# A change to a kernel

A Trainium2 kernel in Tile. Each change is traced through the code before it is run; then its result is given, and at the end why.

## The inputs

From the reference program:

~~~python
D_MODEL = 2048
BATCH = 1
SEQ = 256
DEPTH = 2
N_EVEN = (DEPTH + 1) // 2
N_ODD = DEPTH // 2
SB_HEADS = 8
SB_HEAD_DIM = 128
SB_WIDTH = SB_HEADS * SB_HEAD_DIM
SB_BLOCK = 128
GLA_HEADS = 8
GLA_DK = 64
GLA_DV = 128
GLA_K_WIDTH = GLA_HEADS * GLA_DK
GLA_V_WIDTH = GLA_HEADS * GLA_DV
GLA_GATE_RANK = 16
GLA_GATE_TAU = 16.0
GLA_CHUNK = 64
IN_SPLITS = [SB_WIDTH, 2 * SB_WIDTH, 3 * SB_WIDTH,
             3 * SB_WIDTH + GLA_K_WIDTH,
             3 * SB_WIDTH + 2 * GLA_K_WIDTH,
             3 * SB_WIDTH + 2 * GLA_K_WIDTH + GLA_V_WIDTH,
             3 * SB_WIDTH + 2 * GLA_K_WIDTH + 2 * GLA_V_WIDTH]
IN_WIDTH = 3 * SB_WIDTH + 2 * GLA_K_WIDTH + 2 * GLA_V_WIDTH + GLA_GATE_RANK
MIX_WIDTH = SB_WIDTH + GLA_V_WIDTH
S5_GROUP = 16
S5_GROUPS = D_MODEL // S5_GROUP
S5_STATE = 64
S5_DT_MIN = 1e-3
S5_DT_MAX = 1e-1
D_FF = ((8 * D_MODEL + 3 * 256 - 1) // (3 * 256)) * 256
NORM_EPS = 1e-6
kernel_name = "hybrid_stickbreak_gla_s5_trunk"
~~~

The reference program's inputs, by name, type and shape:

~~~text
x: float32 [1, 256, 2048]
norm_gains: float32 [2, 4, 2048]
w_in: float32 [1, 2048, 6160]
w_gate_up: float32 [1, 16, 512]
b_gate: float32 [1, 512]
gla_norm_gain: float32 [1, 1024]
w_out: float32 [1, 2048, 2048]
s5_lambda_re: float32 [1, 128, 64]
s5_lambda_im: float32 [1, 128, 64]
s5_log_step: float32 [1, 128]
s5_b_re: float32 [1, 128, 64, 16]
s5_b_im: float32 [1, 128, 64, 16]
s5_c_re: float32 [1, 128, 16, 64]
s5_c_im: float32 [1, 128, 16, 64]
s5_d: float32 [1, 2048]
w_glu: float32 [1, 2048, 4096]
w_ffn_in: float32 [2, 2048, 11264]
w_ffn_out: float32 [2, 5632, 2048]
~~~

## The kernel

This version passes the check below. Parts that the changes do not touch are left out, as marked.

~~~python
from contextlib import ExitStack
import numpy as np
import concourse.bass as bass
import concourse.tile as tile
from concourse import mybir
F32 = mybir.dt.float32
F32R = mybir.dt.float32r
I32 = mybir.dt.int32
AF = mybir.ActivationFunctionType
ALU = mybir.AluOpType
AX = mybir.AxisListType
PSUM = bass.MemoryType.PSUM
DRAM = bass.MemoryType.DRAM
# ... lines 14 to 28 left out
C_ID, C_TRI, C_SB, C_ONE, C_PAR = 0, 128, 256, 384, 640
C_M16 = C_PAR + 2
C_W = C_M16 + 16
# ... lines 32 to 37 left out
        self.real, self.least, self.fixed, self.per, self.ns = real, least, fixed, per, 0.0
# ... lines 39 to 51 left out
class Stream:
# ... lines 53 to 71 left out
    def part(self, tag, name, dt=F32R):
        return self.pool.tile([128, 2, 512], dt, tag=tag, name=name, bufs=self.part_bufs)
# ... lines 74 to 107 left out
        got, self.split[self.used] = self.split[self.used], None
        self.used += 1
        return got
class Kern:
# ... lines 112 to 117 left out
    def pump(self):
# ... lines 119 to 121 left out
        for _ in range(len(self.bg)):
# ... lines 123 to 132 left out
            if g is not None:
                self.bg.append(g)
    def step(self):
        self.urgent = [g for g in self.urgent if next(g, self) is not self]
    def products(self, ps, acts, tb, u, part):
        hi, lo = part
# ... lines 139 to 145 left out
    def linear(self, blocks, acts, evac, opening=None, mid=None, hooks=None, spare=None):
        nc, ws = self.nc, self.ws
        units = len(acts) // 2
        G = 4
        for bi, nb in enumerate(blocks):
            closing = mid is not None and bi == len(blocks) - 1
            pt = self.plin([128, 2, 512])
            ps = [pt[:, 0, :], self.pbig([128, 512]) if closing else pt[:, 1, :]]
            def mm(tb, uu, part):
                self.products(ps[tb], acts, tb, uu, part)
# ... lines 156 to 193 left out
    def pairwise(self, blocks, acts, evac, hooks):
        ws = self.ws
        pt = [self.plin([128, 2, 512]) for _ in blocks]
        n, units = 0, len(acts) // 2
        for c in range(0, units, 2):
            for nb, p in zip(blocks, pt):
                for u in (c, c + 1):
# ... lines 201 to 204 left out
                    part = ws.next(self.ahead)
                    for tb in range(2):
                        self.products(p[:, tb, :], acts, tb, u, part)
# ... lines 208 to 213 left out
    def uid(self):
        self._n = getattr(self, "_n", 0) + 1
        return self._n
    def rstds(self, sums, width=D, between=None):
        nc = self.nc
        vs = [self.pool.tile([128, 4], F32, tag="rs", name=f"rs{self.uid()}", bufs=6) for _ in sums]
        cols = [[v[:, i:i + 1] for i in range(4)] for v in vs]
        for ss, (s, q, r, t) in zip(sums, cols):
            nc.vector.tensor_reduce(s, ss, axis=AX.X, op=ALU.add)
        for s, q, r, t in cols:
            nc.scalar.activation(q, s, AF.Sqrt, scale=1.0 / width, bias=self.eps)
# ... lines 225 to 237 left out
    def split_to(self, hi, lo, src, scale=None):
        nc = self.nc
        if scale is None:
            nc.scalar.copy(hi, src)
            nc.vector.tensor_sub(lo, src, hi.bitcast(F32))
        else:
            nc.scalar.activation(hi, src, AF.Identity, scale=scale)
            nc.vector.scalar_tensor_tensor(lo, src, scale, hi.bitcast(F32), op0=ALU.mult, op1=ALU.subtract)
    def new_x(self):
        self.xh = self.pool.tile([128, 16, 256], F32R, tag="XH", name=f"xh{self.uid()}")
        self.xl = self.pool.tile([128, 16, 256], F32R, tag="XL", name=f"xl{self.uid()}")
    def gcol(self, layer, n):
        return (layer * 4 + n) * 16
    def turn(self, tb, k4, gcol):
        p = self.pbig([128, 4, 128])
# ... lines 253 to 255 left out
        self.turned(p, 4 * k4, slice(tb * 128, (tb + 1) * 128), gcol)
    def turned(self, p, k0, tok, gcol):
        nc = self.nc
        g = [self.gT[:, gcol + k0 + j:gcol + k0 + j + 1] for j in range(4)]
        for j in range(4):
            nc.scalar.activation(self.xh[:, k0 + j, tok], p[:, j, :], AF.Identity, scale=g[j])
# ... lines 262 to 264 left out
    def plin(self, shape):
        return self.psum.tile(shape, F32, tag="lin", name=f"lin{self.uid()}", bufs=2)
    def pbig(self, shape):
        return self.psum.tile(shape, F32, tag="big", name=f"big{self.uid()}", bufs=2)
    def post(self, layer, which, final=False, hold=()):
        nc, pool = self.nc, self.pool
        gb = pool.tile([128, D], F32, tag="T8", name=f"gb{self.uid()}", bufs=3)
        nc.gpsimd.dma_start(gb, self.io["norm_gains"][layer, which:which + 1, :].to_broadcast([128, D]))
        yg = [pool.tile([128, D], F32, tag="T8", name=f"yg{self.uid()}", bufs=3) for _ in range(2)]
        ss = [pool.tile([128, 4], F32, tag="ss", name=f"ss{self.uid()}", bufs=4) for _ in range(2)]
        self.hss = [pool.tile([128, 4], F32, tag="hss", name=f"hss{self.uid()}", bufs=4) for _ in range(2)]
        def evac(nb, tb, ps):
            c = slice(nb * 512, (nb + 1) * 512)
# ... lines 278 to 282 left out
        def close(tb, r=None):
            if r is None:
                (r,) = self.rstds([ss[tb]])
            def update(nb):
                c = slice(nb * 512, (nb + 1) * 512)
                h, y = self.h[tb][:, c], yg[tb][:, c]
                if final and tb == 0 and nb == 3:
                    nc.scalar.activation(y, y, AF.Identity, scale=r)
# ... lines 291 to 295 left out
            for nb in range(4):
                if tb == 0 and nb in hold:
                    self.rest.append(lambda nb=nb: update(nb))
# ... lines 299 to 302 left out
    def junk(self):
        return self.pool.tile([128, 512], F32, tag="junk", name=f"junk{self.uid()}", bufs=1)
# ... lines 305 to 308 left out
        io, ws = self.io, self.ws
# ... lines 310 to 329 left out
        io, ws = self.io, self.ws
# ... lines 331 to 336 left out
    def ffn(self, layer, final, mid, enter):
        nc, tc = self.nc, self.tc
        with ExitStack() as stack:
# ... lines 340 to 342 left out
            def opening(mm):
# ... lines 344 to 349 left out
                parts.append(ws.next(2))
                mm(0, 1, parts[1])
                self.close(1, *self.rstds([self.yss[1]], between=lambda: ws.fill(ws.used + 2)))
                for j in (2, 3):
                    parts.append(ws.next(1))
# ... lines 355 to 362 left out
                fp = stack.enter_context(tc.tile_pool(name=f"ffn{layer}", bufs=1))
# ... lines 364 to 368 left out
            def turn_a(a, k):
                yield
                p = self.pbig([128, 2, 4, 128])
# ... lines 372 to 377 left out
            for part, (a0, a1) in enumerate(self.PARTS):
                def evac_in(nb, tb, ps, a0=a0):
                    j, w = nb
                    if w == 0:
                        if tb == 0:
                            while self.urgent:
                                self.step()
                            at[0] = fp.tile([128, 2, 512], F32, tag="a", name=f"a{self.uid()}", bufs=1)
                        nc.scalar.activation(at[0][:, tb, :], ps, AF.Silu, scale=rs[tb])
# ... lines 387 to 389 left out
                    if tb == 1:
                        self.urgent.append(turn_a(at[0], 4 * (j - a0)))
                self.linear([(j, w) for j in range(a0, a1) for w in range(2)], self.acts_x(), evac_in,
                            opening=opening if part == 0 else None, hooks={4.5: lambda: self.squares(0), 5.5: lambda: self.squares(1), 6.5: stats} if part == 0 else None)
                acts = [(ah[:, k, :], al[:, k, :]) for k in range(4 * (a1 - a0))]
                if part == 2:
                    self.got["in"] = True
                    if layer == 0:
                        self.ws.limit = self.glu_chunk
                if part == 0:
                    evac, close, yg, gb, ss = self.post(layer, 3, final, (2,) if final else (2, 3))
                    self.yg = yg
                def evac_out(nb, tb, ps, part=part):
                    y = yg[tb][:, nb * 512:(nb + 1) * 512]
                    if part == 0:
                        nc.scalar.copy(y, ps)
                        return
                    nc.vector.tensor_add(y, ps, y)
                    if part == 2:
                        nc.scalar.activation(self.junk(), y, AF.Square, accum_out=ss[tb][:, nb:nb + 1])
                        while self.rest:
                            self.rest.pop(0)()
                        gain = lambda: nc.vector.tensor_mul(y, y, gb[:, nb * 512:(nb + 1) * 512])
                        if final and nb == 3 and tb == 1:
                            self.rest.append(gain)
# ... lines 415 to 418 left out
                self.linear(range(4), acts, evac_out, mid=mid if part == 2 else None)
    def build(self):
        nc, tc, io = self.nc, self.tc, self.io
        with tc.tile_pool(name="main", bufs=1) as pool, \
                tc.tile_pool(name="psum", bufs=2, space=PSUM) as psum, \
                tc.tile_pool(name="dram", bufs=1, space=DRAM) as dram, \
                tc.manual_schedule():
            self.pool, self.psum, self.dram = pool, psum, dram
# ... lines 427 to 429 left out
            def enter():
                self.pools.close()
                self.sp = self.pools.enter_context(tc.tile_pool(name="s5a", bufs=1))
                self.got = {}
                self.budget = 700.0
                self.bg.append(self.s5_prep())
# ... lines 436 to 441 left out
            self.close(1, *self.rstds([self.yss[1]], between=self.rest.pop()))
    def start(self):
# ... lines 444 to 446 left out
        self.ws = Stream(nc, pool, 3, 5)
        self.plan()
        self.sel = pool.tile([128, C_W - C_PAR], F32, name="sel")
# ... lines 450 to 460 left out
        nc.sync.dma_start(self.sel, io["consts"][:, C_PAR:])
# ... lines 462 to 464 left out
        self.hss = [pool.tile([128, 4], F32, tag="hss", name=f"hss_{tb}", bufs=4) for tb in range(2)]
    IN_ORDER = (3072, 3584, 4096, 4608, 5120, 5632, 0, 1024, 2048, 512, 1536, 2560)
    def t4(self, shape, what, dt=F32):
        return self.mp.tile(shape, dt, tag="T4", name=f"{what}{self.uid()}", bufs=6)
    def layer0(self):
        nc, tc, pool, io = self.nc, self.tc, self.pool, self.io
        nc.scalar.preload_act_table(AF.Sqrt)
        mp = self.pools.enter_context(tc.tile_pool(name="mix0", bufs=1))
# ... lines 473 to 477 left out
        self.S = mp.tile([128, 3, 8, 128], F32, tag="S", name="S")
# ... lines 479 to 482 left out
        self.got = {}
        rs, sc = [None, None], [None, None]
        def turn4(k4):
            p = self.pbig([128, 4, 256])
# ... lines 487 to 490 left out
            if k4 == 0:
                q = self.pbig([128, 128])
# ... lines 493 to 495 left out
            self.turned(p, 4 * k4, slice(0, 256), 0)
# ... lines 497 to 504 left out
        def evac(n0, tb, ps):
            scale = rs[tb]
            if n0 in (3072,):
                scale = sc[tb][:, 0:1]
            elif n0 in (0, 512):
                scale = sc[tb][:, 1:2]
            if n0 in (5120, 5632):
                return self.gla_gate(n0, tb, ps, scale)
            if n0 in (4096, 4608):
                dst = self.gv[:, tb, n0 - 4096:n0 - 3584]
            else:
                if tb == 0:
                    self.got["open"] = self.t4([128, 2, 512], f"tok{n0}_")
                dst = self.got["open"][:, tb, :]
            nc.scalar.activation(dst, ps, AF.Identity, scale=scale)
            if tb == 1:
                self.got[n0] = self.got.get("open")
        self.gv = pool.tile([128, 2, 1024], F32, tag="T8", name="gv", bufs=3)
        self.sr = pool.tile([128, 2, 1024], F32, tag="T8", name="sr", bufs=3)
# ... lines 524 to 533 left out
        self.linear(range(2, 4), acts, evac, mid=lambda: self.turn(0, 0, self.gcol(0, 2)),
                    spare=lambda: [[self.t4([128, 2, 512], "hl", F32R) for _ in range(2)] for _ in range(3)])
    def acts_x(self):
        return [(self.xh[:, k, :], self.xl[:, k, :]) for k in range(16)]
    def run_until(self, key):
        while key not in self.got:
            assert self.bg
            self.pump()
    def need(self, *keys):
        while not all(k in self.got for k in keys):
            yield
    def feat(self, src, dst):
        yield
        nc = self.nc
        p = self.pbig([128, 2, 4, 128])
# ... lines 549 to 552 left out
        nc.vector.tensor_copy(dst.rearrange("p k (b t) -> p b k t", b=2), p)
    def softplus_neg_abs(self, dst, src):
        nc = self.nc
        nc.scalar.activation(dst, src, AF.Abs)
        nc.scalar.activation(dst, dst, AF.Exp, scale=-1.0)
        nc.scalar.activation(dst, dst, AF.Ln, bias=1.0)
    def gla_gate(self, n0, tb, ps, rs):
        nc = self.nc
        n = n0 - 5120
        if "grow" not in self.got:
            g = self.got["grow"] = self.t4([128, 1024], "grow")
            nc.gpsimd.dma_start(g, self.io["gla_norm_gain"].to_broadcast([128, 1024]))
        x = self.sr[:, tb, n:n + 512]
        nc.scalar.activation(x, ps, AF.Silu, scale=rs)
        nc.vector.tensor_mul(x, x, self.got["grow"][:, n:n + 512])
        if tb == 1:
            nc.scalar.preload_act_table_set(EXPSET)
            self.got[n0] = True
    def gla(self, rs):
# ... lines 572 to 585 left out
        nc.scalar.copy(self.msk, mf)
# ... lines 587 to 593 left out
        p = self.pbig([128, 512])
# ... lines 595 to 599 left out
        p2 = self.pbig([128, 512])
# ... lines 601 to 604 left out
        nc.scalar.copy(lr[:, 0, :], p[0:16, 0:256])
# ... lines 606 to 608 left out
        p = self.pbig([128, 4, 256])
# ... lines 610 to 612 left out
        for f in range(4):
            nc.scalar.activation(z[:, f, :], p[:, f, :], AF.Identity, bias=bg[:, f:f + 1])
# ... lines 615 to 619 left out
        one = self.ones
        for f in range(4):
            for tb in range(2):
                c = slice(tb * 128, (tb + 1) * 128)
# ... lines 624 to 627 left out
        q = self.got.pop(3072)
# ... lines 629 to 631 left out
        k = self.got.pop(3584)
        yield from self.feat(k, kT)
        self.got["qk"] = True
        yield
        S = [self.S[:, i] for i in range(3)]
        def products(out, la, ra, sa, ta, put):
            p = self.pbig([128, 8, 128])
            for f in range(4):
                for par in range(2):
                    pr = slice(par * 64, par * 64 + 64)
                    nc.tensor.matmul(p[:, 4 * par + f, :], lhsT=la[pr, f, sa:sa + 128], rhs=ra[pr, f, ta:ta + 128], start=True, stop=True)
            yield
            put(out, p)
        d = mp.tile([128, 2, 8], F32, name="qk")
        nc.vector.tensor_mul(q, q, k)
        nc.vector.tensor_reduce(d, q.rearrange("t b (h x) -> t b h x", h=8), axis=AX.X, op=ALU.add)
# ... lines 648 to 654 left out
        mix = self.got.pop(256)
        yield from products(S[1], mix, mix, 0, 128, lambda o, p: nc.vector.tensor_copy(o, p))
        for li, b in enumerate((64, 32, 16, 8, 4, 2, 1)):
            yield from self.need(2 * b + 1)
            mix = self.got.pop(2 * b + 1)
# ... lines 660 to 664 left out
            p = self.pbig([128, 4, 2, 128])
# ... lines 666 to 674 left out
        o = pool.tile([128, 2, 1024], F32, tag="T8", name="go", bufs=3)
        oss = mp.tile([128, 16], F32, name="oss")
        for tb in range(2):
            p = self.pbig([128, 8, 128])
# ... lines 679 to 682 left out
            nc.scalar.copy(o[:, tb, :].rearrange("p (h d) -> p h d", h=8), p)
# ... lines 684 to 686 left out
            nc.vector.tensor_reduce(oss[:, tb * 8:tb * 8 + 8], sq, axis=AX.X, op=ALU.add)
        self.got["scores"] = True
# ... lines 689 to 701 left out
        self.got.pop("grow")
        for tb in range(2):
# ... lines 704 to 708 left out
            p = self.pbig([128, 8, 128])
# ... lines 710 to 712 left out
            tok = slice(tb * 128, (tb + 1) * 128)
            self.split_to(self.og[:, 0, :, tok], self.og[:, 1, :, tok], p)
        self.got["gla"] = True
    def gla_levels(self):
# ... lines 717 to 722 left out
        a, b = slice(0, 128), slice(128, 256)
        nc.vector.tensor_sub(de[:, :, a], cum[:, :, a], cum[:, :, 127:128].to_broadcast([128, 4, 128]))
        nc.scalar.activation(de[:, :, b], cum[:, :, b], AF.Exp, scale=tau)
        yield
        nc.scalar.activation(de[:, :, a], de[:, :, a], AF.Exp, scale=-tau)
# ... lines 728 to 730 left out
        self.got[256] = mix
        yield
        for i, b in enumerate((64, 32, 16, 8, 4, 2, 1)):
            def view(t):
                return t.rearrange("p f (n w) -> p (f n) w", w=2 * b)
            while sum(1 for k in self.got if k in (256, 129, 65, 33, 17, 9, 5, 3)) > 1:
# ... lines 737 to 740 left out
            nb = vc.shape[1]
            nc.vector.tensor_sub(vd, vc, vc[:, :, b - 1:b].to_broadcast([128, nb, 2 * b]))
            yield
            nc.scalar.activation(vd[:, :, 0:b], vd[:, :, 0:b], AF.Exp, scale=-tau)
            nc.scalar.activation(vd[:, :, b:], vd[:, :, b:], AF.Exp, scale=tau)
            yield
            for par in range(2):
                pr = slice(64 * par, 64 * par + 64)
                out = qd[pr, :, :, 64 * par:64 * par + 64].rearrange("d f t (n b) -> d (f t) n b", b=b)
                x, y = (v[pr, :, b:].rearrange("d (f n) b -> d f n b", f=8) for v in (vd, vq))
                nc.vector.tensor_mul(out, x, y)
            nc.vector.tensor_mul(vd[:, :, 0:b], vd[:, :, 0:b], vk[:, :, 0:b])
            self.got[2 * b + 1] = (de, qd)
            yield
    def sb_group(self, g):
# ... lines 756 to 760 left out
        yield from self.feat(self.got.pop(g * 512), qT)
        yield from self.need(1024 + g * 512)
        kT = self.t4([128, 4, 256], "skT")
        yield from self.feat(self.got.pop(1024 + g * 512), kT)
        yield
        mask = self.cst[:, C_SB - C_TRI:C_SB - C_TRI + 384].unsqueeze(1).to_broadcast([128, 2, 384])
        tri, one = self.cst[:, 0:128], self.ones
        W = []
        for pair in range(2):
            z = self.t4([128, 2, 384], "sz")
            l = self.t4([128, 2, 384], "sl")
            p = self.pbig([128, 2, 512])
# ... lines 773 to 777 left out
            nc.scalar.copy(z, p[:, :, 0:384])
# ... lines 779 to 784 left out
            p = self.pbig([128, 2, 512])
# ... lines 786 to 795 left out
            W.append(z)
        yield from self.need(2048 + g * 512)
        v = self.got.pop(2048 + g * 512)
        yield from self.need("scores")
        if self.os is None:
            self.os = mp.tile([128, 2, 8, 256], F32R, tag="S", name="os")
        p = self.pbig([128, 4, 256])
# ... lines 803 to 805 left out
            nc.tensor.matmul(p[:, i, 128:256], lhsT=v[:, 1, i * 128:(i + 1) * 128], rhs=z[:, 256:384], start=False, stop=True)
        yield
        self.split_to(self.os[:, 0, 4 * g:4 * g + 4, :], self.os[:, 1, 4 * g:4 * g + 4, :], p)
        self.got[f"sb{g}"] = True
    def s5_prep(self):
        nc, sp, io = self.nc, self.sp, self.io
# ... lines 812 to 821 stand in the diff
            return sp.tile(shape, F32, tag="pw", name=f"{what}{self.uid()}", bufs=4)
        sm = st("sm").rearrange("p (s n) -> p s n", n=64)
        sl = [sm[:, i, :] for i in range(32)]
        lre, lim, dt = sl[0], sl[1], sl[2][:, 0:1]
        dma(lre, io["s5_lambda_re"][0])
        dma(lim, io["s5_lambda_im"][0])
        dma(sl[3][:, 0:1], io["s5_log_step"].rearrange("o g -> g o"))
# ... lines 829 to 835 stand in the diff
            V.tensor_scalar(r, x, -87.3, 88.0, op0=ALU.max, op1=ALU.min)
            V.tensor_scalar(k, r, LOG2E, MAGIC, op0=mul, op1=add)
            V.tensor_scalar_add(k, k, -MAGIC)
            V.scalar_tensor_tensor(r, k, -LN2[0], r, op0=mul, op1=add)
            yield True
            V.scalar_tensor_tensor(r, k, -LN2[1], r, op0=mul, op1=add)
# ... lines 842 to 856 left out
        V.tensor_scalar(k, th, 0.6366197723675814, MAGIC, op0=mul, op1=add)
# ... lines 858 to 866 left out
        V.scalar_tensor_tensor(sn, sn, 1.0, r, op0=add, op1=mul)
# ... lines 868 to 874 left out
        V.tensor_scalar(m, k, 0.25, MAGIC, op0=mul, op1=add)
# ... lines 876 to 890 left out
        L = [[lam[:, ri, :, mm] for mm in range(9)] for ri in range(2)]
# ... lines 892 to 921 left out
        w = pw([128, 2, 2, 64], "lam8")
        for ri in range(2):
            V.tensor_copy(w[:, ri], L[ri][8].unsqueeze(1).to_broadcast([128, 2, 64]))
        drow = pw([16, 128], "drow")
        dma(drow, io["s5_d"].rearrange("o (k c) -> (o k) c", c=128))
# ... lines 927 to 929 left out
        p = self.pbig([128, 3, 128])
        for ri in range(2):
            nc.tensor.transpose(p[:, ri, :], w[:, ri].rearrange("g d p -> g (d p)"), self.ident)
        nc.tensor.transpose(p[:, 2, 0:16], drow, self.ident[0:16, 0:16])
        self.lam8 = sp.tile([128, 4, 64], F32, name="lam8")
        dp = sp.tile([128, 16], F32, name="dp")
        yield
        for e in range(2):
            pr = slice(64 * e, 64 * e + 64)
            V.tensor_copy(self.lam8[pr, 0, :], p[pr, 0, pr])
            V.tensor_copy(self.lam8[pr, 1, :], p[pr, 0, pr])
            V.tensor_scalar_mul(self.lam8[pr, 2, :], p[pr, 1, pr], -1.0)
            V.tensor_copy(self.lam8[pr, 3, :], p[pr, 1, pr])
        l16 = self.lam16 = sp.tile([128, 4, 64], F32, name="lam16")
# ... lines 944 to 953 left out
        B = st("B").rearrange("g (r p h) -> g r p h", r=2, p=64)
        dma(B[:, 0], io["s5_b_re"][0])
        dma(B[:, 1], io["s5_b_im"][0])
        yield
        yield
        for p0 in range(0, 64, 16):
            ps = slice(p0, p0 + 16)
            n = pw([128, 2, 16, 16], "bt")
            crb, cib = (c[:, ps].unsqueeze(2).to_broadcast([128, 16, 16]) for c in (cr, ci))
            gb = g16.unsqueeze(1).to_broadcast([128, 16, 16])
            V.tensor_mul(n[:, 0], cib, B[:, 1, ps])
            V.tensor_mul(n[:, 1], cib, B[:, 0, ps])
            V.tensor_mul(B[:, 0, ps], crb, B[:, 0, ps])
            yield True
            V.tensor_mul(B[:, 1, ps], crb, B[:, 1, ps])
            V.tensor_sub(B[:, 0, ps], B[:, 0, ps], n[:, 0])
            V.tensor_add(B[:, 1, ps], B[:, 1, ps], n[:, 1])
            yield True
            V.tensor_mul(B[:, 0, ps], B[:, 0, ps], gb)
            V.tensor_mul(B[:, 1, ps], B[:, 1, ps], gb)
            yield True
        yield
        late = []
# ... lines 977 to 990 stand in the diff
        dma(C[:, 0], io["s5_c_re"][0])
        dma(C[:, 1], io["s5_c_im"][0])
        yield
        yield
# ... lines 995 to 1012 stand in the diff
        t = st("et")
        kp = t[:, 1408:1888].rearrange("p (k x) -> p k x", k=2)
        def fetch(n):
# ... lines 1016 to 1023 stand in the diff
            for h0 in range(0, 16, 4):
                b = [B[:, ri, :, h0:h0 + 4].rearrange("g p h -> g h p") for ri in range(2)]
                for j in range(8):
                    while late:
                        late.pop(0)()
                    o = pw([128, 4, 2, 64], "win")
                    if j == 7:
                        for ri in range(2):
                            nc.scalar.copy(o[:, :, ri, :], b[ri])
                    else:
                        l = [L[ri][7 - j].unsqueeze(1).to_broadcast([128, 4, 64]) for ri in range(2)]
                        tt = pw([128, 2, 4, 64], "tt")
                        V.tensor_mul(o[:, :, 0, :], l[0], b[0])
                        V.tensor_mul(tt[:, 0], l[1], b[1])
                        V.tensor_mul(o[:, :, 1, :], l[0], b[1])
                        yield
# ... lines 1040 to 1046 stand in the diff
        self.bg.append(win())
        nc.gpsimd.memset(kp[:, :, 0:112], 0.0)
        nxt = fetch(0)
        for k in range(16):
            for half in range(2):
                et, bt = nxt
# ... lines 1053 to 1056 left out
                p = self.pbig([128, 128])
                for ri in range(2):
                    for q in range(2):
                        r = 64 * half + 32 * q
                        nc.tensor.matmul(p[r:r + 32, :], lhsT=bt[:, q, ri, :], rhs=et[:, q, ri, 0:128], start=(ri == 0), stop=(ri == 1))
                yield
                pr = slice(64 * half, 64 * half + 64)
# ... lines 1064 to 1097 stand in the diff
        def normed(tb, nb, r, eng):
            o, i = (t[tb][:, nb * 512:(nb + 1) * 512] for t in (un, self.h))
            if eng is nc.scalar:
                eng.activation(o, i, AF.Identity, scale=r)
            else:
                eng.tensor_scalar_mul(o, i, r)
# ... lines 1104 to 1110 left out
        normed(0, 2, r0, nc.vector)
        normed(0, 3, r0, nc.vector)
        (r1,) = self.rstds([self.hss[1]])
        for nb, eng in enumerate((nc.vector, nc.vector, nc.scalar, nc.scalar)):
            normed(1, nb, r1, eng)
        while len(wt) < 7:
# ... lines 1117 to 1132 stand in the diff
        lam8, lam16 = (t.rearrange("p (a r) g -> p a r g", a=2) for t in (self.lam8, self.lam16))
        def scan(hf):
            g = slice(32 * hf, 32 * hf + 32)
            def step(lam, N, P, t):
                nc.vector.tensor_mul(t[1], lam[1], P[..., ::-1, :])
                yield
                nc.vector.tensor_mul(t[0], lam[0], P)
                yield
                nc.vector.tensor_add(N, N, t[1])
                yield
                nc.vector.tensor_add(N, N, t[0])
# ... lines 1144 to 1153 stand in the diff
            lam = [lam16[:, a, :, g] for a in range(2)]
            for c in range(4, 32, 2):
                t = s5.tile([128, 2, 2, 32], F32, tag=f"sc{hf}", name=f"sc{hf}_{c}", bufs=2)
                yield from step(lam, X[:, c, :, g], X[:, c - 2, :, g], [t[:, 0], t[:, 1]])
            yield from pairs(3)
        def steps(sc, n, other=None):
            for _ in range(n):
# ... lines 1161 to 1164 left out
        def tile_of(G):
            return (self.pbig if G < 2 else self.plin)
        def stage_a(G, tb):
            if tb == 0:
                Vt[G] = tile_of(G)([128, 4, 256])
            p = Vt[G]
            for k in range(4):
                kt = 4 * G + k
# ... lines 1173 to 1196 stand in the diff
        def stage_t(G):
            p = tile_of(G)([128, 2, 4, 128])
            for ri in range(2):
                for k in range(4):
                    nc.tensor.transpose(p[:, ri, k, :], Xt[G][:, k, ri, :], self.ident)
            for ri in range(2):
                dst = X[:, 1:33, ri, 16 * G:16 * G + 16].rearrange("p c (k q) -> p k q c", q=4)
                nc.scalar.copy(dst, p[:, ri].rearrange("p k (q c) -> p k q c", q=4))
        def within(G):
            y = Y[G] = (self.plin if G < 2 else self.pbig)([128, 4, 256])
            for k in range(4):
# ... lines 1208 to 1221 stand in the diff
            stage_a(G, 1)
        stage_v(0)
# ... lines 1224 to 1241 stand in the diff
        stage_b(3)
        stage_x(3)
# ... lines 1244 to 1277 stand in the diff
                    nc.vector.transpose(y[:, i].rearrange("p (c j) -> p j c", j=8), Y[G][:, 2 * (u % 2) + i].rearrange("p (e j h) -> p j e h", e=2, j=8))
                nc.scalar.activation(y, y, AF.Gelu)
                nc.scalar.copy(self.xh[:, 2 * u:2 * u + 2], y)
                gs.append(y)
            steps(s1, n)
            for u, g in zip(us, gs):
                hi, lo = self.xh[:, 2 * u:2 * u + 2], self.xl[:, 2 * u:2 * u + 2]
                nc.vector.tensor_sub(lo, g, hi.bitcast(F32))
        ws.limit = len(ws.loaded)
        ws.fill(ws.used + 4)
# ... lines 1288 to 1290 left out
        ws.limit = None
# ... lines 1292 to 1299 left out
        hooks[10] = more(0, 3)
        self.glu(s5, hooks)
    def glu(self, s5, hooks):
        nc, ws = self.nc, self.ws
        got = {}
        def evac(nb, tb, ps):
# ... lines 1306 to 1312 stand in the diff
                got["p"] = self.post(1, 1)
            _, close, yg, gb, ss = got["p"]
            c = slice(j * 512, (j + 1) * 512)
            y = yg[tb][:, c]
            nc.vector.tensor_mul(y, ps, got["s"][:, tb, :])
            nc.scalar.activation(self.junk(), y, AF.Square, accum_out=ss[tb][:, j:j + 1])
# ... lines 1319 to 1321 left out
        def spare():
            t = [self.sp.tile([128, 4, 512], F32R, tag="st", name=f"hl{i}", bufs=2) for i in range(2)]
            t = [x[:, i:i + 2, :] for x in t for i in (0, 2)]
            x = s5.tile([128, 4224], F32R, tag="X", name="hlx")
# ... lines 1326 to 1333 left out
def host_layout(inputs):
    arrays = {n: np.ascontiguousarray(inputs[n]) for n in INPUTS}
    for n in INPUTS:
        if n.startswith("s5_") and n != "s5_d":
            a = arrays[n][0]
            arrays[n] = np.ascontiguousarray(a.reshape((64, 2) + a.shape[1:]).swapaxes(0, 1).reshape((1,) + a.shape))
    arrays.update(constants())
    return arrays
def kernel(**inputs):
# ... lines 1343 to 1346 left out
    io = {n: nc.dram_tensor(n, a.shape, mybir.dt.from_np(a.dtype), kind="ExternalInput").ap() for n, a in arrays.items()}
    io["out"] = nc.dram_tensor("out", (1, 256, D), F32, kind="ExternalOutput").ap()
# ... lines 1349 to 1351 left out
~~~

## The check

Each version is built for the chip and then run in the instruction-level simulator with its race detector on. The run must end, and the outputs must be finite and agree with the reference within bounds. A version can fail by a data race, a semaphore race, a deadlock, NaN or inf, wrong values, a read of memory that it has not written, or a refusal by the build. The simulator fills memory that was never written with NaN and refuses most reads of bytes that still belong to an earlier tile. Tile gives a tile its slot at its first write; tiles of one tag take their slots in the order in which the code first writes them, while other ready work may be reordered; a deadlock over slots is found when the kernel is built.

## Change 1, to the kernel above

~~~diff
--- before.py
+++ after.py
@@ -812,10 +812,10 @@
         V, dma = nc.vector, nc.sync.dma_start
         mul, add, sub = ALU.mult, ALU.add, ALU.subtract
         dram = self.dram
-        self.win_d = dram.tile([2, 64, 16, 8, 128], F32, name="win_d")
-        self.e_d = dram.tile([2, 64, 2, 64, 144], F32, name="e_d")
-        self.t_d = dram.tile([128, 16, 8, 128], F32, name="t_d")
-        bb_d = dram.tile([2, 64, 2, 64, 32], F32, name="bb_d")
+        self.win_d = dram.tile([16, 8, 2, 64, 128], F32, name="win_d")
+        self.e_d = dram.tile([2, 64, 64, 288], F32, name="e_d")
+        self.t_d = dram.tile([16, 8, 128, 128], F32, name="t_d")
+        bb_d = dram.tile([2, 64, 64, 64], F32, name="bb_d")
         def st(what):
             return sp.tile([128, 2048], F32, tag="st", name=f"{what}{self.uid()}", bufs=2)
         def pw(shape, what):
@@ -829,7 +829,7 @@
         g16 = sl[4][:, 0:16]
         for e in range(2):
             dma(g16[64 * e:64 * e + 64], io["norm_gains"][1, 0].rearrange("(g e h) -> e g h", e=2, h=16)[e])
-        lam = sp.tile([128, 2, 64, 9], F32, name="lam")
+        lam = sp.tile([128, 2, 64, 9], F32, tag="lam", name="lam", bufs=1)
         for _ in range(20):
             yield
         def exp(out, x, k, r, ib):
@@ -977,14 +977,17 @@
         def flush():
             while late:
                 late.pop(0)()
-        win_g, e_g, bb_g = (t.rearrange(r) for t, r in ((self.win_d, "e g h j x -> (e g) h j x"), (self.e_d, "e g r p x -> (e g) r p x"), (bb_d, "e g r p x -> (e g) r p x")))
+        win_g = self.win_d.rearrange("h j e g x -> (e g) h j x")
+        def put(d, p0, o):
+            for e in range(2):
+                dma(d[e, p0:p0 + o.shape[1]].rearrange("p g x -> g p x"), o[64 * e:64 * e + 64])
         for p0 in range(0, 64, 8):
             flush()
-            o = pw([128, 2, 8, 2, 16], "bb")
+            o = pw([128, 8, 2, 2, 16], "bb")
             for ri in range(2):
                 for e in range(2):
-                    nc.scalar.activation(o[:, ri, :, e, :], B[:, ri, p0:p0 + 8], AF.Identity, scale=self.sel[:, e:e + 1])
-            late.append(lambda o=o, p0=p0: dma(bb_g[:, :, p0:p0 + 8], o.rearrange("g r p e h -> g r p (e h)")))
+                    nc.scalar.activation(o[:, :, ri, e, :], B[:, ri, p0:p0 + 8], AF.Identity, scale=self.sel[:, e:e + 1])
+            late.append(lambda o=o, p0=p0: put(bb_d, p0, o.rearrange("g p r e h -> g p (r e h)")))
             yield
         flush()
         C = st("C").rearrange("g (r h p) -> g r h p", r=2, h=16)
@@ -995,18 +998,19 @@
         for p0 in range(0, 64, 2):
             flush()
             o = pw([128, 2, 2, 9, 16], "ed")
+            od = [o[:, :, ri] for ri in range(2)]
             l = [lam[:, ri, p0:p0 + 2, :].unsqueeze(3).to_broadcast([128, 2, 9, 16]) for ri in range(2)]
             c = [C[:, ri, :, p0:p0 + 2].rearrange("g h p -> g p h").unsqueeze(2).to_broadcast([128, 2, 9, 16]) for ri in range(2)]
             tt = pw([128, 2, 2, 9, 16], "tt")
-            V.tensor_mul(o[:, 0], c[0], l[0])
+            V.tensor_mul(od[0], c[0], l[0])
             V.tensor_mul(tt[:, 0], c[1], l[1])
-            V.tensor_mul(o[:, 1], c[0], l[1])
+            V.tensor_mul(od[1], c[0], l[1])
             yield
             V.tensor_mul(tt[:, 1], c[1], l[0])
-            V.tensor_sub(o[:, 0], o[:, 0], tt[:, 0])
-            o1, t1 = (x.rearrange("g p m h -> g (p m h)") for x in (o[:, 1], tt[:, 1]))
+            o0, o1, t0, t1 = (x.rearrange("g p m h -> g p (m h)") for x in (od[0], od[1], tt[:, 0], tt[:, 1]))
+            V.tensor_sub(o0, o0, t0)
             V.scalar_tensor_tensor(o1, o1, -1.0, t1, op0=mul, op1=sub)
-            late.append(lambda o=o, p0=p0: dma(e_g[:, :, p0:p0 + 2], o.rearrange("g r p m h -> g r p (m h)")))
+            late.append(lambda o=o, p0=p0: put(self.e_d, p0, o.rearrange("g p r m h -> g p (r m h)")))
             yield
         flush()
         yield
@@ -1016,8 +1020,7 @@
             c = 704 * (n % 2)
             et, bt = (t[:, a:b].rearrange("p (q r x) -> p q r x", q=2, r=2) for a, b in ((c, c + 576), (c + 576, c + 704)))
             for d, s in ((et, self.e_d), (bt, bb_d)):
-                for e in range(2):
-                    dma(d[64 * e:64 * e + 64], s[e, 2 * n:2 * n + 2].rearrange("q r p x -> p q r x"))
+                dma(d.rearrange("p q r x -> p q (r x)"), s.rearrange("e p g x -> (e p) g x")[:, 2 * n:2 * n + 2])
             return et, bt
         def win():
             late = []
@@ -1040,7 +1043,7 @@
                         V.tensor_mul(tt[:, 1], l[1], b[0])
                         V.tensor_sub(o[:, :, 0, :], o[:, :, 0, :], tt[:, 0])
                         V.tensor_add(o[:, :, 1, :], o[:, :, 1, :], tt[:, 1])
-                    late.append(lambda o=o, h0=h0, j=j: dma(win_g[:, h0:h0 + 4, j, :], o.rearrange("g h r p -> g h (r p)")))
+                    late.append(lambda o=o, h0=h0, j=j: dma(win_g[:, h0:h0 + 4, 7 - j], o.rearrange("g h r p -> g h (r p)")))
                     yield
             late.pop(0)()
             self.got["win"] = True
@@ -1064,34 +1067,42 @@
                 nc.scalar.copy(kp[pr, k % 2, 112:240], p[pr])
             V.scalar_tensor_tensor(kp[:, k % 2, 112:128], self.sel[:, 2:18], dp[:, k:k + 1], kp[:, k % 2, 112:128], op0=mul, op1=add)
             yield
-            if k % 2:
-                td = self.t_d[8 * k - 8:8 * k + 8].rearrange("(k g) h j x -> (g h) k j x", k=2)
-                for j in range(8):
-                    dma(td[:, :, j, :], kp[:, :, 112 - 16 * j:240 - 16 * j])
+            for g in range(8):
+                a = kp[16 * g:16 * g + 16, k % 2, 0:128]
+                dma(self.t_d[:, :, 8 * k + g], bass.AP(a.tensor, a.offset, [a.ap[0], (16, 8), (1, 128)]))
         yield from self.need("in", "win")
         self.ring = [st("ring0"), st("ring1")]
         t = self.pool.tile([128, 2, 2048], F32, tag="XH", name="ring23")
         self.ring += [t[:, 0], t[:, 1]]
+        self.ring23 = t.rearrange("p a x -> p (a x)")
         self.wt = [self.s5_load("w", u, self.ring[u]) for u in range(4)]
+        t = self.pool.tile([128, 4, 1024], F32, tag="XL", name="t0")
+        self.s5_load("t", 0, t, 4)
+        self.Tt = {kt: t[:, kt].rearrange("p (g x) -> p g x", g=8) for kt in range(4)}
+        self.Et, self.e_at = {}, {}
+        for kt in range(2):
+            self.e_halves(kt, [pw([128, 2, 2, 144], f"e{kt}{i}") for i in range(2)])
+        self.e_load(2, sp.tile([128, 4, 2, 144], F32, tag="lam", name="e2", bufs=1))
         def loan(u):
             self.wt.append(self.s5_load("w", u, self.ws.buffer(f"w{u}").rearrange("p c n -> p (c n)")))
         self.ws.loans += [lambda u=u: loan(u) for u in range(4, 7)]
-    def s5_load(self, what, u, t):
+    def s5_load(self, what, u, t, n=2):
         dma = self.nc.sync.dma_start
         if what == "w":
             t = t.rearrange("p (e g x) -> p e g x", e=2, g=8)
-            for e in range(2):
-                dma(t[:, e], self.win_d[e, 8 * u:8 * u + 8].rearrange("g h j x -> (h j) g x"))
-        elif what in ("t", "t1"):
-            n = 16 if what == "t" else 8
-            t = t.rearrange("p (g x) -> p g x", g=n)
-            dma(t, self.t_d[n * u:n * u + n].rearrange("g h j x -> (h j) g x"))
+            dma(t, self.win_d.rearrange("h j e g x -> (h j) e g x")[:, :, 8 * u:8 * u + 8])
         else:
-            t = t.rearrange("p (s e x) -> p s e x", s=8, e=2)
-            for e in range(2):
-                pr = slice(64 * e, 64 * e + 64)
-                dma(t[pr, :, e, :], self.e_d[e, 4 * u:4 * u + 4].rearrange("q r p x -> p (q r) x")[:, :, 16:144])
+            dma(t.rearrange("p k x -> p (k x)"), self.t_d.rearrange("h j g x -> (h j) (g x)")[:, 1024 * u:1024 * (u + n)])
         return t
+    def e_load(self, kt, t):
+        self.e_at[kt] = t
+        self.nc.sync.dma_start(t.rearrange("p q r x -> p (q r x)"), self.e_d.rearrange("e p g x -> (e p) (g x)")[:, 1152 * kt:1152 * kt + 1152])
+        self.Et[kt] = [t[:, q] for q in range(4)]
+    def e_halves(self, kt, ts):
+        self.Et[kt], self.e_at[kt] = [], ts
+        for i, t in enumerate(ts):
+            self.nc.sync.dma_start(t.rearrange("p q r x -> p (q r x)"), self.e_d.rearrange("e p g x -> (e p) (g x)")[:, 1152 * kt + 576 * i:1152 * kt + 576 * i + 576])
+            self.Et[kt] += [t[:, 0], t[:, 1]]
     def layer1(self):
         nc, tc, pool, ws = self.nc, self.tc, self.pool, self.ws
         un, ring, wt = self.yg, self.ring, self.wt
@@ -1117,16 +1128,24 @@
             ws.loans.pop(0)()
         def t8(name):
             return pool.tile([128, 2048], F32, tag="T8", name=name, bufs=3)
-        Tt, Et, eb = {}, {}, []
-        def load_t(u, t):
-            t = self.s5_load("t", u, t)
-            Tt[2 * u], Tt[2 * u + 1] = t[:, 0:8], t[:, 8:16]
+        Tt, Et = self.Tt, self.Et
+        def load_t(kt, t):
+            n = t.shape[1] // 1024
+            t = t.rearrange("p (k x) -> p k x", k=n)
+            self.s5_load("t", kt, t, n)
+            for i in range(n):
+                Tt[kt + i] = t[:, i].rearrange("p (g x) -> p g x", g=8)
+        def e_slot(t):
+            return t[:, 0:1152].rearrange("p (q r x) -> p q r x", q=4, r=2)
+        def part(what, i):
+            return ws.part(("whi", "wlo")[i % 2], f"{what}{i}_", F32).rearrange("p c n -> p (c n)")
         wt.append(self.s5_load("w", 7, t8("w7")))
-        for u in range(2):
-            for kt in (2 * u, 2 * u + 1):
-                Tt[kt] = self.s5_load("t1", kt, ws.part(("whi", "wlo")[kt % 2], f"t{kt}_", F32).rearrange("p c n -> p (c n)"))
+        for kt in range(4, 10):
+            load_t(kt, part("t", kt))
         s5 = self.pools.enter_context(tc.tile_pool(name="s5b", bufs=1))
-        U = pool.tile([128, 16, 2, 128], F32, tag="XL", name="U")
+        def u4(name, dt=F32):
+            return s5.tile([128, 1024], dt, tag="U", name=name, bufs=4)
+        U = {}
         X = s5.tile([128, 4224], F32, tag="X", name="X").rearrange("p (c r g) -> p c r g", c=33, r=2)
         nc.gpsimd.memset(X[:, 0], 0.0)
         Vt, Xt, Y = {}, {}, {}
@@ -1144,10 +1163,7 @@
                 yield
             def pairs(c):
                 l = [lam8[:, a, :, g].unsqueeze(1).to_broadcast([128, 15, 2, 32]) for a in range(2)]
-                if hf or c == 3:
-                    t = [s5.tile([128, 4, 2, 128], F32, tag="v", name=f"pt{hf}{c}{i}", bufs=2).rearrange("p k e x -> p (k e x)") for i in range(2)]
-                else:
-                    t = [ws.part(tag, f"pt{tag}", F32).rearrange("p c n -> p (c n)") for tag in ("whi", "wlo")]
+                t = [u4(f"pt{hf}{c}{i}") if hf or c == 3 else part(f"pt{hf}{c}", i) for i in range(2)]
                 t = [x[:, 0:960].rearrange("p (c r g) -> p c r g", r=2, g=32) for x in t]
                 return step(l, X[:, c:c + 29:2, :, g], X[:, c - 1:c + 28:2, :, g], t)
             yield from pairs(2)
@@ -1173,24 +1189,25 @@
                 nc.tensor.transpose(p[:, k, tb * 128:(tb + 1) * 128], un[tb][:, kt * 128:(kt + 1) * 128], self.ident)
         def stage_v(G):
             p = Vt[G]
-            v = Vt[G] = s5.tile([128, 4, 2, 128], F32, tag="v", name=f"v{G}", bufs=2)
+            v = Vt[G] = part("v", G).rearrange("p (k e x) -> p k e x", k=4, e=2)
             for k in range(4):
                 dst = v[:, k].rearrange("p e (h j) -> p j (e h)", j=8)
-                nc.vector.transpose(dst, p[:, k].rearrange("p (c j) -> p j c", j=8))
+                nc.vector.transpose(dst, p[:, k].rearrange("p (c j) -> p j c", j=8)[:, ::-1])
         def stage_b(G):
             p = tile_of(G)([128, 4, 2, 128])
             for k in range(4):
                 for e in range(2):
                     nc.tensor.transpose(p[:, k, e, :], Vt[G][:, k, e, :], self.ident)
-            nc.scalar.copy(U[:, 4 * G:4 * G + 4], p)
+            U[G] = u4(f"U{G}").rearrange("p (k e x) -> p k e x", k=4, e=2)
+            nc.scalar.copy(U[G], p)
         def stage_x(G):
             p = tile_of(G)([128, 4, 2, 2, 64])
-            Xt[G] = s5.tile([128, 4, 2, 128], F32, tag="xt", name=f"xt{G}", bufs=2)
+            Xt[G] = part("xt", G).rearrange("p (k r x) -> p k r x", k=4, r=2)
             for k in range(4):
                 kt = 4 * G + k
                 for e in range(2):
                     for q in range(4):
-                        nc.tensor.matmul(p[32 * q:32 * q + 32, k, e], lhsT=U[:, kt, e, 32 * q:32 * q + 32], rhs=wt[kt // 2][:, e, 4 * (kt % 2) + q, :], start=True, stop=True)
+                        nc.tensor.matmul(p[32 * q:32 * q + 32, k, e], lhsT=U[G][:, k, e, 32 * q:32 * q + 32], rhs=wt[kt // 2][:, e, 4 * (kt % 2) + q, :], start=True, stop=True)
             copy = nc.vector.tensor_copy if G < 2 else nc.scalar.copy
             for k in range(4):
                 copy(Xt[G][:, k].rearrange("p r (e s) -> p e r s", e=2), p[:, k])
@@ -1208,14 +1225,8 @@
                 kt = 4 * G + k
                 for e in range(2):
                     for q in range(4):
-                        nc.tensor.matmul(y[32 * q:32 * q + 32, k, 128 * e:128 * e + 128], lhsT=U[:, kt, e, 32 * q:32 * q + 32],
+                        nc.tensor.matmul(y[32 * q:32 * q + 32, k, 128 * e:128 * e + 128], lhsT=U[G][:, k, e, 32 * q:32 * q + 32],
                                          rhs=Tt[kt][:, 2 * q + e, :], start=(k % 2 == 0 and e == 0), stop=False, skip_group_check=True)
-        def more_eb(t):
-            nc.gpsimd.memset(t, 0.0)
-            eb.append(t)
-            load_e(len(eb) - 1)
-        def load_e(kt):
-            Et[kt] = self.s5_load("e", kt, eb[kt % 5])
         for G in range(4):
             stage_a(G, 0)
         for G in range(3):
@@ -1224,18 +1235,16 @@
         stage_v(1)
         stage_b(0)
         stage_a(3, 1)
-        load_t(2, t8("t2"))
-        load_t(3, t8("t3"))
+        load_t(10, t8("t10"))
         stage_b(1)
         stage_v(2)
         stage_v(3)
         stage_x(0)
         stage_x(1)
         stage_b(2)
-        load_t(4, ring[0])
-        load_t(5, ring[1])
-        load_t(6, ring[2])
-        load_t(7, ring[3])
+        self.e_load(3, e_slot(ring[0]))
+        self.e_load(4, e_slot(ring[1]))
+        load_t(12, self.ring23)
         stage_t(0)
         stage_t(1)
         stage_x(2)
@@ -1244,34 +1253,36 @@
         ws.limit = None
         for _ in range(3):
             ws.load()
-        more_eb(t8("eb0"))
+        for kt in (5, 6):
+            self.e_load(kt, e_slot(t8(f"e{kt}")))
         s0, s1 = scan(0), scan(1)
         steps(s0, 5)
         stage_t(2)
         stage_t(3)
         within(0)
         within(1)
-        for i in range(2):
-            more_eb(t8(f"eb{1 + i}"))
         within(2)
-        for i in range(2):
-            more_eb(ring[i])
+        self.e_load(7, e_slot(t8("e7")))
         within(3)
         steps(s0, 11)
         self.new_x()
         nc.scalar.preload_act_table(AF.Gelu)
         def out(G, n=0):
             for kt in range(4 * G, 4 * G + 4):
-                et = Et.pop(kt).rearrange("p (q r) e x -> p q r (e x)", q=4)
+                et = Et.pop(kt)
                 for ri in range(2):
-                    for q in range(4):
-                        nc.tensor.matmul(Y[G][32 * q:32 * q + 32, kt % 4, :], lhsT=X[:, 0:32, ri, 4 * kt + q], rhs=et[:, q, ri, :],
-                                         start=False, stop=(kt % 2 == 1 and ri == 1), skip_group_check=True)
-                if kt + 5 < 16:
-                    load_e(kt + 5)
+                    for e in range(2):
+                        pr = slice(64 * e, 64 * e + 64)
+                        for q in range(4):
+                            nc.tensor.matmul(Y[G][32 * q:32 * q + 32, kt % 4, 128 * e:128 * e + 128], lhsT=X[pr, 0:32, ri, 4 * kt + q], rhs=et[q][pr, ri, 16:144],
+                                             start=False, stop=(kt % 2 == 1 and ri == 1 and e == 1), skip_group_check=True)
+                if kt in (0, 1):
+                    self.e_halves(kt + 8, self.e_at[kt])
+                elif kt < 8:
+                    self.e_load(kt + 8, self.e_at[kt])
             us = range(2 * G, 2 * G + 2)
             gs = []
-            ys = s5.tile([128, 2, 2, 256], F32, tag="xt", name=f"y{G}", bufs=2)
+            ys = u4(f"y{G}").rearrange("p (a i x) -> p a i x", a=2, i=2)
             for u in us:
                 y = ys[:, u % 2]
                 for i in range(2):
@@ -1306,7 +1317,7 @@
             j, w = nb
             if w == 0:
                 if tb == 0:
-                    got["s"] = s5.tile([128, 2, 512], F32, tag="v", name=f"gsg{self.uid()}", bufs=2)
+                    got["s"] = s5.tile([128, 2, 512], F32, tag="U", name=f"gsg{self.uid()}", bufs=4)
                 nc.scalar.activation(got["s"][:, tb, :], ps, AF.Sigmoid)
                 return
             if "p" not in got:
~~~

### Trace

1. Hunks in order.
- DRAM tiles `win_d`, `e_d`, `t_d`, `bb_d` get new axis orders.
- `lam` gets `tag="lam", bufs=1`.
- New `put`; `bb` becomes `[128,8,2,2,16]` (p r e h).
- `ed` is indexed (p r m h) through `od`.
- `fetch` issues one DMA per tensor.
- `win` is stored at `7 - j`.
- `t_d` is written through a hand-built AP; `t0` (tag "XL"), E tiles (tags "pw", "lam") load in prep.
- `s5_load`, `e_load`, `e_halves`.
- T for kt 4..9 goes into `ws.part` tiles; `U` becomes four tiles of tag "U".
- `pairs`, `v`, `xt` use `part` or `u4`; `stage_v` reverses j.
- Load order changes; `more_eb` and its memsets go.
- `out` uses K=64 matmuls per e; `ys` and `gsg` move to tag "U".

2. Layouts. `put(bb_d, p0, ...)` writes `d[e, p0:p0+8]` as g p x with x = (r e h) = 64. `e_d` has x = (r m h) = 2·144 = 288. `fetch` reads `(e p) g x` at g = 2n, 2n+1: 576 and 128 elements, matching `et` and `bt`. `e_load` takes 1152 = 4·288 columns at 1152·kt; kt = 15 ends at 18432 = 64·288. `od[ri]` is `[128,2,9,16]` and merges only `(m h)`, which is contiguous. These agree.

3. Does the reversal of j agree? The old store gave T[j] = `kp[112-16j : 240-16j]`. The new AP `(16, 8), (1, 128)` gives index j' the columns 16j'..16j'+128, the old T[7-j']; the last column is 239, inside 240. `win` goes to `7 - j`, and `stage_v` reads `[:, ::-1]`, so U holds j' too. The overlap is on the source side, and the Trainium skill, DMA: Bandwidth & Descriptors, allows a source to repeat. All three are reversed alike.

4. T coverage: kt 0..3 in `t0`, 4..9 in parts, `load_t(10, t8)` has n = 2, `load_t(12, ring23)` has n = 4. All 16 are loaded. E coverage: 0, 1 halves, 2 "lam", 3, 4 ring, 5..7 T8, and 8..15 reload `e_at[kt]` after the matmuls that read it. Columns 16:144 of written data are read, so the removed memsets leave no unwritten read.

5. Do slots of "whi"/"wlo" run out? `Stream(nc, pool, 3, 5)` suggests 5 part slots per tag; the constructor is left out. t4, t6, t8 hold three "whi" slots until `within(1)`/`within(2)`. v0 is released after `stage_b(0)`, v2 after `stage_b(2)`. xt0 is written in `stage_x(0)` while v2 is live: 3 + 2 = 5. xt2 follows `stage_t(0)`. "wlo" at `stage_x(1)`: t5, t7, t9, v3, xt1 = 5. xt3 follows `stage_t(1)` and `stage_b(3)`. `pt02` 0 and 1 then meet three T tiles and xt2/xt3: 5 again. With 5 slots this fits exactly; with 3, v0 would wait on `within(1)`, which needs U.

6. Tag "U", 4 slots. U0..U3 are released by `within(G)`, all issued before `steps(s0, 11)`. The first 5 steps of s0 are one from `pairs(2)`, which uses `part`, and four from the c loop. The c loop has 14·4 = 56 yields, so `pairs(3)` of s0 comes after `within(3)`. Later: two pt tiles per scan plus `ys`; y0 is released in `out(0)`. The calls of `out` and `steps` are left out; at most 2 + 2 + 1 could overlap, and no printed line shows that.

7. "XL" and "XH". `t0` takes the slot of `xl` after `need("in", "win")` and is released after `within(0)`; `ring23` after `within(3)`; `new_x` tiles are first written in `out(0)`. "lam": e2 is 4608 bytes, the same as `lam`, whose last reader is in `win`. "pw": four tiles of 2304 bytes take four slots after `win` ends. T8: `un`×2 and w7 hold three slots; t10 follows `stage_a(3, 1)`, e5 takes the other `un` slot, e6 takes w7's after `stage_x(3)`, e7 takes t10's after `within(2)`. No cycle appears. Pool s5b: "v" and "xt" (2·4 KiB each) give way to "U" (4·4 KiB), the same total.

8. Accumulation flags. `within` starts each bank and quadrant once at `k % 2 == 0 and e == 0`; `Y[G]` is 4·256 fp32 = two banks, bank = (kt % 4)//2. `out` adds with `start=False` onto columns that `within` wrote. The sum over partitions `pr` equals the old sum with zero blocks.

9. Neighbours on TensorE in `out`. With kt = 0, ri = 0: e = 0 issues four matmuls with operands at partitions 0..63, outputs at quadrants q = 0..3, columns 0..127 of bank 0. e = 1 follows directly with operands at partitions 64..127, the same quadrants, columns 128..255 of the same bank. Then ri = 1, e = 0 returns to rows 0..63. These are row tiles (0, 32q) and (64, 32q) writing one bank and quadrant, 128 fp32 columns each. The same holds at kt = 7 and kt = 15. The old code used `X[:, 0:32, ...]`, all 128 rows, one row tile.

10. Is anything ordering them? The Trainium skill, PSUM — Partial Sum Buffer, states that different row tiles cannot access one bank at the same time, that software has to synchronise them, and that such writes raise the collision error at four or more columns. The Trainium skill, TensorE: Matmul & The Clock Gate, states that matmuls in distinct row groups run concurrently, starting a few nanoseconds apart; in-order start and end does not keep them apart. Tile gives two TensorE instructions queue order only. The passing `products` in `gla` places `par` at `p[:, 4 * par + f, :]`, 4·128·4 = 2048 bytes apart, one bank per row tile; the new code puts the two halves 512 bytes apart. `skip_group_check=True` concerns accumulation groups, and no wait stands between e = 0 and e = 1. This is a PSUM bank conflict.

11. Remaining build risks: the reversed PSUM read in `nc.vector.transpose`, the hand-built AP starting at partition 16g, and the 4-dim "w" load (e g x, x contiguous 128). The Trainium skill does not say that these are refused; dim 0 steps partitions and later steps stay within the row.

12. Weighing. Layouts, index reversal and slot counts close, the part slots with no margin and resting on left-out lines. A slot deadlock or a refusal at build would come first but is only possible. The bank conflict of steps 9 and 10 is present on every schedule from the first `out(0)`; it could also be refused by a builder check. The forecast is a failure by PSUM bank conflict between row tiles.

Verdict before the run: it fails with a data race (chance of passing: 30 in 100).

### Result

The version failed with a data race.

~~~text
PsumBankConflict: PSUM bank conflict (core 0): PE WRITE(lin431_9606) and the earlier PE WRITE(lin431_9606) both use PSUM bank 0, partitions 0-31, and nothing orders them: the earlier instruction is PE instruction #5603 and engine PE is only synchronized with PE instructions through #5538. PSUM collision: two Tensor Engine matmuls from different row tiles (stationary operands at SBUF partitions 0 and 64, tiling mode 64x32) write the same PSUM bank quadrant (partitions 0-31 and 0-31) without ordering. The PE array runs different row tiles of one tiling mode concurrently; on trn2 this is NRT error 1004 (PSUM_COLLISION) at 4 or more fp32 columns per matmul and silently wrong sums at 1-2 columns.
Prior Instruction I-9821 :  PE Matmult wait:S[Pool_49]>=4 out=[dt.float32@lin431_9606_set:[[1024, 32], [1, 128]]] in=[dt.float32@e00393_9018_set+16:[[576, 64], [1, 128]], dt.float32@X_9267_set:[[4224, 64], [128, 32]]] start_tensor_calc=False stop_tensor_calc=False tile_size=(64, 32) tile_position=(0, 0) 
Current Instruction I-9825 :  PE Matmult out=[dt.float32@lin431_9606_set+128:[[1024, 32], [1, 128]]] in=[dt.float32@e00393_9018_set+36880:[[576, 64], [1, 128]], dt.float32@X_9267_set+270336:[[4224, 64], [128, 32]]] start_tensor_calc=False stop_tensor_calc=False tile_size=(64, 32) tile_position=(64, 0) 
~~~

## Trying a fix

Steps 9 and 10 found this. I-9821, at tile position (0, 0), and I-9825, at (64, 0), are the e = 0 and e = 1 matmuls of `out(0)` on `lin431_9606`, bank 0, partitions 0-31, 128 columns apart. Each row tile needs its own bank of Y.

~~~diff
--- before.py
+++ after.py
@@ -1221,11 +1221,11 @@
                 nc.scalar.copy(dst, p[:, ri].rearrange("p k (q c) -> p k q c", q=4))
         def within(G):
-            y = Y[G] = (self.plin if G < 2 else self.pbig)([128, 4, 256])
+            y = Y[G] = (self.plin if G < 2 else self.pbig)([128, 2, 4, 128])
             for k in range(4):
                 kt = 4 * G + k
                 for e in range(2):
                     for q in range(4):
-                        nc.tensor.matmul(y[32 * q:32 * q + 32, k, 128 * e:128 * e + 128], lhsT=U[G][:, k, e, 32 * q:32 * q + 32],
-                                         rhs=Tt[kt][:, 2 * q + e, :], start=(k % 2 == 0 and e == 0), stop=False, skip_group_check=True)
+                        nc.tensor.matmul(y[32 * q:32 * q + 32, e, k, :], lhsT=U[G][:, k, e, 32 * q:32 * q + 32],
+                                         rhs=Tt[kt][:, 2 * q + e, :], start=(k == 0), stop=False, skip_group_check=True)
         for G in range(4):
             stage_a(G, 0)
@@ -1275,6 +1275,6 @@
                         pr = slice(64 * e, 64 * e + 64)
                         for q in range(4):
-                            nc.tensor.matmul(Y[G][32 * q:32 * q + 32, kt % 4, 128 * e:128 * e + 128], lhsT=X[pr, 0:32, ri, 4 * kt + q], rhs=et[q][pr, ri, 16:144],
-                                             start=False, stop=(kt % 2 == 1 and ri == 1 and e == 1), skip_group_check=True)
+                            nc.tensor.matmul(Y[G][32 * q:32 * q + 32, e, kt % 4, :], lhsT=X[pr, 0:32, ri, 4 * kt + q], rhs=et[q][pr, ri, 16:144],
+                                             start=False, stop=(kt % 4 == 3 and ri == 1), skip_group_check=True)
                 if kt in (0, 1):
                     self.e_halves(kt + 8, self.e_at[kt])
@@ -1287,5 +1287,5 @@
                 y = ys[:, u % 2]
                 for i in range(2):
-                    nc.vector.transpose(y[:, i].rearrange("p (c j) -> p j c", j=8), Y[G][:, 2 * (u % 2) + i].rearrange("p (e j h) -> p j e h", e=2, j=8))
+                    nc.vector.transpose(y[:, i].rearrange("p (c j) -> p j c", j=8), Y[G][:, :, 2 * (u % 2) + i].rearrange("p e (j h) -> p j e h", j=8))
                 nc.scalar.activation(y, y, AF.Gelu)
                 nc.scalar.copy(self.xh[:, 2 * u:2 * u + 2], y)
~~~

With e outermost, each half of Y fills one 2 KiB bank, so rows 0-63 write only the first bank and rows 64-127 only the second. `start` at k = 0 opens each bank and quadrant once. Size and slots stay the same. The vector transpose now reads across two banks with the same number of dimensions, a small risk. Wrong values or a race later than `out(0)` may have been hidden; a pass is more likely than not. Chance of passing: 77 in 100.

The patched version passed the check.

The run confirms that one bank of `Y[G]` per row tile clears the conflict, and that values agree in the simulator (not run on a chip). It cures the fault and keeps the K=64 split; no wait is added. "needs its own bank" is too strong, since a wait would also do, and "rows 0-63 write only the first bank" holds for `out` only: `within` contracts all 128 rows into both banks. No hunk was tested alone.

## Why change 1 failed

The rule stands in the message and in the Trainium skill, PSUM — Partial Sum Buffer: different row tiles may not write one bank and quadrant at once, and software has to keep them apart. Before the change `out` contracted all 128 rows in each matmul, one row tile, so queue order was enough.

By the same page a chip raises error 1004 at four or more columns; these write 128 (not run on a chip).

The trace in hindsight. Steps 9 and 10 decided it, and they hold. Step 5's five slots per tag was a guess from `Stream(nc, pool, 3, 5)`; step 6 rested on left-out calls of `out` and `steps`, as it says; step 11 left three build risks open. The failing version built and ran to `out`, so no slot deadlock or refusal by the build occurred. The patched version keeps every layout but that of `Y[G]`, the j reversal, the hand-built AP and the slot plan, so nothing that steps 2 to 7 and 11 examine fails this check; it does not show how many part slots there are. Step 8's placing of the banks fits the failing version; in the patched one the bank is e.

To carry over. When matmuls run in different row tiles, as here with operands that start at partitions 0 and 64, compute the PSUM bank and quadrant of each output. Row tiles of one tiling mode that write the same quadrant need different banks, or a wait or an explicit drain between them, since disjoint columns and queue order do not separate such row tiles.
